# A change to a kernel

A Trainium2 kernel in raw Bass. Each change is traced through the code before it is run; then its result is given, and at the end why.

## The inputs

From the reference program:

~~~python
D_MODEL = 1024
BATCH = 1
SEQ = 256
DEPTH = 2
CONV_CH = D_MODEL // 2
CONV_WIDTH = 31
SB_HEADS = 8
SB_HEAD_DIM = 64
SB_WIDTH = SB_HEADS * SB_HEAD_DIM
Q_BLOCK = 128
EV_IN = 2 * CONV_CH + 3 * SB_WIDTH
EV_OUT_IN = CONV_CH + SB_WIDTH
LRU_WIDTH = D_MODEL
LRU_BLOCKS = 8
LRU_BLOCK_SIZE = LRU_WIDTH // LRU_BLOCKS
LRU_CONV_WIDTH = 4
LRU_C = 8.0
N_GROUPS = 4
EXPERTS_PER_GROUP = 4
N_EXPERTS = N_GROUPS * EXPERTS_PER_GROUP
TOP_K = 2
GROUP_SCORE_K = 2
D_FF_EXPERT = 512
MOE_BLOCK = 128
N_EVEN = (DEPTH + 1) // 2
N_ODD = DEPTH // 2
EPS = 1e-6
GRID_W = 64
CTX_LEN = 256
HEAD_DIM = 64
BLOCK = 128
WINDOW = 128
A_HEADS = 4
A_KV_HEADS = 2
B_HEADS = 4
B_KV_HEADS = 2
C_HEADS = 8
C_Q_RANK = 256
C_KV_RANK = 128
C_NOPE_DIM = 64
C_ROPE_DIM = 32
C_V_DIM = 64
D_MIX = (A_HEADS + B_HEADS) * HEAD_DIM + C_HEADS * C_V_DIM
D_FF = 4 * D_MODEL
ROPE_THETA = 10000.0
NORM_EPS = 1e-6
NEG_INF = -1e30
DEEPNORM_ALPHA = (2 * DEPTH) ** 0.25
DEEPNORM_BETA = (8 * DEPTH) ** -0.25
def setup_inputs(seed=0):
    out = dict(first_inputs(seed))
    for name, value in second_inputs(seed + 1).items():
        if name != "x":
            out[name + "_2"] = value
    return out
def setup_inputs(seed=0):
    import zlib
    import numpy as np
    out = dict(_drawn_inputs(seed))
    spreads = {}
    factors = {'ev_dw_b': 3.266,
     'ev_ln_g': 3.429,
     'ev_ln_b': 5.492,
     'ev_q_g': 2.865,
     'ev_k_g': 4.342,
     'od_conv_b': 2.675,
     'od_rg_b': 8.0,
     'od_ig_b': 4.665,
     'ctx_2': 6.501,
     'c_ctx_2': 2.748,
     'b_mod_2': 7.107,
     'sink_a_2': 64.0,
     'q_norm_b_2': 8.0,
     'k_norm_b_2': 8.0,
     'mla_q_norm_2': 8.0,
     'mla_kv_norm_2': 8.0,
     'w_uq_2': 5.377,
     'w_uk_2': 5.838}
    for name, (base, spread) in spreads.items():
        noise = np.random.default_rng([zlib.crc32(name.encode()), seed]).standard_normal(out[name].shape)
        drawn = base * np.exp(spread * noise) if base else spread * noise
        out[name] = __import__('jax').numpy.asarray(drawn.astype(out[name].dtype))
    for name, factor in factors.items():
        out[name] = (out[name] * factor).astype(out[name].dtype)
    return out
~~~

## The kernel

This version passes the check below. Parts that the changes do not touch are left out, as marked.

~~~python
import math
from collections import deque
from contextlib import ExitStack
import numpy as np
import concourse.bass as bass
from concourse import mybir
P = 128
CW = 2048
NSLOT = 8
NCHUNK = 24 * 4 + 1 + 14 + 13 + 2 * 96 + 2 * 44
CAP = 128
EPS = 1e-6
# ... lines 13 to 30 left out
NH = 2 * NR
# ... lines 32 to 103 left out
        self.at, self.end, self.real, self.had = {}, {}, False, {}
# ... lines 105 to 108 left out
        assert self.real or key not in self.at
        self.at[key] = (e, self.n[e])
        return self.sem[e]
    def pe(self, *key):
        return self._name("pe", key)
    def dve(self, *key):
        return self._name("dve", key)
    def act(self, *key):
        return self._name("act", key)
# ... lines 118 to 123 left out
    def wait_ge(self, eng, *key):
        if self.real:
            self._ge(eng, *self.at[key])
# ... lines 127 to 133 left out
class Rota:
    def __init__(self, banks, before=None):
        self.banks, self.i, self.of = banks, 0, {}
        self.held = dict(before.held) if before else {}
    def take(self, *key):
        self.put(self.banks[self.i % len(self.banks)], *key)
        self.i += 1
    def put(self, b, *key):
        self.of[key] = (b, self.held.get(b))
        self.held[b] = key
F32, R = mybir.dt.float32, mybir.dt.float32r
ALU, ACT, AX = mybir.AluOpType, mybir.ActivationFunctionType, mybir.AxisListType
MUL, ADD, MAX, MIN, SUB = ALU.mult, ALU.add, ALU.max, ALU.min, ALU.subtract
# ... lines 147 to 150 left out
def k8(ap, n):
    return ap.rearrange("p (k n) -> p k n", n=n)
def bc(ap, n):
    return ap.unsqueeze(1).broadcast_to([ap.shape[0], n, ap.shape[1]])
def build(nc, d):
    plan, freed = [], []
    with ExitStack() as ctx:
# ... lines 158 to 170 left out
        bank = [ctx.enter_context(nc.psum_tensor(f"bank{i}", [P, 512], F32)) for i in range(8)]
# ... lines 172 to 181 left out
        XX = k8(XXt[:, :], 512)
        HH = k8(HHt[:, :], 512)
        X1, H1, O1 = XX[:, :, 0:256], HH[:, :, 0:256], HH[:, :, 256:512]
# ... lines 185 to 189 left out
        def con_(name, rows=slice(0, P), a=0, b=None):
# ... lines 191 to 214 left out
        def ring_of(key):
            return ring[slot_of[key]]
        def loaded(eng, key):
            eng.wait_ge(slot_sem[slot_of[key]], 16 * turn_of[key])
# ... lines 219 to 226 left out
        def bank_of(pe, st, rota, *key):
            b, before = rota.of[key]
            if before is not None:
                st.wait_ge(pe, "evicted", before)
            return bank[b]
# ... lines 232 to 273 left out
        class Behind:
# ... lines 275 to 278 left out
            def begin(self, dve):
                M, g, _ = self.at(0)
                M.dve_zero(dve, g)
# ... lines 282 to 285 left out
            def pe(self, pe, i):
                M, g, k = self.at(i)
                if k < 8:
                    M.pe_chunk(pe, g, k)
                elif k == 9:
                    M.pe_turn(pe, g, self.rows)
            def act(self, act, i):
                M, g, k = self.at(i)
                if k == 8:
                    M.act_rows(act, g, self.rows)
            def dve(self, dve, i):
                M, g, k = self.at(i)
                if k == 9:
                    M.dve_flush(dve, g)
                    if i + 1 < 10 * len(self.thirds):
                        M.wait_mod(dve, g)
                        M, g, _ = self.at(i + 1)
                        M.dve_zero(dve, g)
        class Dotted:
# ... lines 305 to 307 left out
            def begin(self, dve):
                pass
# ... lines 310 to 314 left out
            def pe(self, pe, i):
                pass
            def act(self, act, i):
                if i == self.first - 1:
                    st = self.M.st
                    loaded(act, ("conds",))
                    for q in range(2):
                        t = act.activation(self.cond[q], ring_of(("conds",))[:, 1024 * q:1024 * q + 1024], ACT.Silu)
                    t.then_inc(st.act("used", ("conds",)), 1)
            def dve(self, dve, i):
                i -= self.first
                if 0 <= i < 24:
                    M, st, key = self.M, self.M.st, (self.which, self.l, i)
                    loaded(dve, key)
                    st.wait_ge(dve, "used", ("conds",))
                    w = k8(ring_of(key), 1024)
                    before = ("column", 2 * i - 1, M.n((i - 1) // 8) - 1) if i else None
                    for a in range(2):
                        for q in range(M.n(i // 8)):
                            j = 2 * i + a
                            if before:
                                st.wait_ge(dve, *before)
                            t = dve.tensor_tensor_reduce(self.prod, w[:, a, :], self.cond[q], 1.0, par_(M.bias, j), MUL, ADD, M.mod[:, j, q:q + 1])
                            before = ("column", j, q)
                            t.then_inc(st.dve(*before), 1)
                    st.at["used", key] = st.at["mod", i // 8] = st.at[before]
# ... lines 341 to 352 left out
            def pe(self, pe):
                st = self.st
                for i in self.early:
                    self.bg.pe(pe, i)
                if self.summed is None:
                    for k in range(8):
                        st.wait_ge(pe, "square", k)
                        t = pe.matmul(self.sum, ones, sqw[:, k, :], start=k == 0, stop=k == 7)
                    t.then_inc(st.pe("sum"), 1)
                for i in self.late:
                    self.bg.pe(pe, i)
            def act(self, act, wait_x=None):
                st = self.st
                if self.summed is None:
                    for k in range(8):
                        wait_x(act, k)
                        act.activation(sqw[:, k, :], X1[:, k, :], ACT.Square).then_inc(st.act("square", k), 1)
                self.summed.wait_ge(act, "sum") if self.summed else st.wait_ge(act, "sum")
                act.activation(std, self.sum, ACT.Sqrt, scale=1.0 / 1024, bias=EPS).then_inc(st.act("root"), 1)
                if self.bg:
                    for i in (*self.early, *self.late):
                        self.bg.act(act, i)
                st.wait_ge(act, "m1")
                for g in sorted(set(self.need)):
                    self.M.wait_mod(act, g)
                for k in range(0, 8, 2):
                    st.wait_ge(act, "n", k)
                    act.activation(H1[:, k, :], sqw[:, k, :], ACT.Identity, scale=m1t[:, k:k + 1],
                                   bias=self.M.mod[:, self.s0 + k, 0:1]).then_inc(st.act("h", k), 1)
# ... lines 382 to 406 left out
            def wait_h(self, eng):
                for k in range(8):
                    self.st.wait_ge(eng, "h", k)
        class First:
# ... lines 411 to 417 left out
            def pe(self, pe):
                st = self.st
                start.wait_ge(pe, "cond")
                for k in range(8):
                    t = pe.matmul(bank[4 + k // 4][:, P * (k % 4):P * (k % 4) + P], condt[:, k:k + 1].broadcast_to([P, P]), ident, start=True, stop=True)
                t.then_inc(st.pe("conditions"), 1)
                for k in range(8):
                    st.wait_ge(pe, "square", k)
                    t = pe.matmul(bank[6][:, 0:256], ones, sqw[:, k, :], start=k == 0, stop=k == 7)
                t.then_inc(st.pe("sum"), 1)
            def act(self, act):
                st = self.st
                st.wait_ge(act, "conditions")
                for i in range(2):
                    t = act.activation(self.cond[:, 512 * i:512 * i + 512], bank[4 + i][:, :], ACT.Copy)
                t.then_inc(st.act("conditions at hand"), 1)
                act.wait_ge(s_x, 16)
                for k in range(8):
                    act.activation(sqw[:, k, :], X1[:, k, :], ACT.Square).then_inc(st.act("square", k), 1)
                st.wait_ge(act, "sum")
                act.activation(std, bank[6][:, 0:256], ACT.Sqrt, scale=1.0 / 1024, bias=EPS).then_inc(st.act("root"), 1)
                for k in range(8):
                    st.wait_ge(act, "n", k)
                    st.wait_ge(act, "m1", k)
                    act.activation(H1[:, k, :], sqw[:, k, :], ACT.Identity, scale=m1t[:, k:k + 1], bias=self.M.mod[:, k, 0:1]).then_inc(st.act("h", k), 1)
# ... lines 443 to 456 left out
            def dve(self, dve):
                st = self.st
                for j in range(2):
                    dve.memset(bank[j][:, :], 0.0).then_inc(st.dve("zero", j), 1)
                st.wait_ge(dve, "conditions at hand")
                self.dot(dve, 0)
                self.dot(dve, 1)
                st.wait_ge(dve, "root")
                dve.reciprocal(rst, std).then_inc(st.dve("rs"), 1)
                st.wait_ge(dve, "rs")
                for k in range(8):
                    dve.tensor_tensor(sqw[:, k, :], X1[:, k, :], rst, MUL).then_inc(st.dve("n", k), 1)
                self.gain(dve, 0)
                self.gain(dve, 1)
                for c in range(2, 8):
                    self.dot(dve, c)
                    self.gain(dve, c)
                st.wait_ge(dve, "m1", 7)
        class Even:
# ... lines 476 to 500 left out
            def steps(self, i):
# ... lines 502 to 504 left out
            def pe(self, pe, norm):
                st = self.st
                first = [bank_of(pe, st, self.ro, "p", j) for j in range(2)]
                for k in range(8):
                    for j, b in enumerate(first):
                        key = ("evin", j)
                        norm.st.wait_ge(pe, "zero", j)
                        loaded(pe, key)
                        norm.st.wait_ge(pe, "h", k)
# ... lines 514 to 582 left out
                st.wait_ge(pe, "centred squares")
# ... lines 584 to 590 left out
            def pv(self, j):
                return bank[self.ro.of["p", j][0]][:, :].rearrange("p (m n) -> p m n", m=2)
            def act(self, act):
                st = self.st
                for j in (2, 3):
                    st.wait_ge(act, "used", ("evin", j))
                    act.activation(self.sg[:, 2 * (j - 2):2 * (j - 2) + 2, :], self.pv(j), ACT.Sigmoid).then_inc(st.act("evicted", ("p", j)), 1)
                for j in range(4, 8):
# ... lines 599 to 601 left out
                    act.activation(self.sq(j), self.pv(j), ACT.Square).then_inc(st.act("square", j), 1)
# ... lines 603 to 606 left out
                for j in (8, 9):
                    self.bg.act(act, j)
                    st.wait_ge(act, "used", ("evin", j))
                    act.activation(self.vt[:, :, 256 * (j - 8):256 * (j - 8) + 256], self.pv(j), ACT.Copy).then_inc(st.act("evicted", ("p", j)), 1)
                for i in range(12):
# ... lines 612 to 627 left out
                    if i >= 4 and i % 2:
# ... lines 629 to 631 left out
                        act.activation(O1[:, 4 + c, :], bank[self.o.of["o", c][0]][:, 0:256], ACT.Copy).then_inc(st.act("evicted", ("o", c)), 1)
# ... lines 633 to 635 left out
                act.activation(sqw[:, 0:4, :], self.cv, ACT.Square).then_inc(st.act("centred squares"), 1)
# ... lines 637 to 639 left out
                for c in range(4):
                    act.activation(O1[:, c, :], self.cv[:, c, :], ACT.Silu, scale=par_("lng", c), bias=par_("lnb", c)).then_inc(st.act("u", c), 1)
# ... lines 642 to 678 left out
            def dve(self, dve):
# ... lines 680 to 711 left out
                for i in range(12):
# ... lines 713 to 717 left out
                        dve.scalar_tensor_tensor(out=s, in0=z[:, 0:384], scalar=0.0, in1=self.az[i % 3], op0=MAX, op1=ADD).then_inc(st.dve("evicted", ("z", i)), 1)
# ... lines 719 to 731 left out
                    for s in self.steps(i):
# ... lines 733 to 737 left out
                dve.tensor_tensor(cv, cv, bc(mu, 4), SUB).then_inc(st.dve("centred"), 1)
                st.wait_ge(dve, "root")
                st.wait_ge(dve, "centred")
                dve.reciprocal(mu, std).then_inc(st.dve("r"), 1)
                st.wait_ge(dve, "r")
# ... lines 743 to 752 stand in the diff
                self.ro = Rota(list(range(6)))
# ... lines 754 to 767 stand in the diff
                    loaded(pe, key)
                    for m in range(2):
# ... lines 770 to 778 stand in the diff
                st, mod = self.st, self.M.mod
# ... lines 780 to 792 stand in the diff
            def act(self, act):
                for j in range(4):
                    self.bg.act(act, self.first + j)
            def wait_ge(self, eng, key):
                self.st.wait_ge(eng, key)
        class Moe:
            def __init__(self, l, bg, M, first, n):
                self.l, self.st, self.more, self.bg, self.M, self.next = l, stage(f"moe{l}"), stage(f"more{l}"), bg, M, None
                self.steps = range(first - 4, first), range(first, first + n), range(first + n, 10 * len(bg.thirds))
                wk, at = area(MW)
                self.rows = [k8(f_(work[:, 0:2048]), 1024), k8(halves["HH"][:, :].bitcast(F32), 512)]
                self.rowsr = [k8(r_(work[:, 0:2048]), 1024), k8(halves["HH"][:, :], 512)]
                self.sl = work[:, 2048:2560]
                self.sc, self.bi, self.top, self.sel, self.gate, self.mask, self.pq = [wk(32) for _ in range(7)]
# ... lines 807 to 822 left out
                perm, both, rows, prod = self.yg[0][:, 0:16 * NH], self.yg[0][:, 384:640], self.yg[0][0:1, 640:640 + 16 * NH], self.yg[1][:, 0:32 * NH]
# ... lines 824 to 891 left out
            def split_act(self, act, *which):
                st, n = self.st, len(self.high)
                for i in which:
                    key, nth = self.w[i], self.nth[i]
                    loaded(act, key)
                    if nth >= n:
                        st.wait_ge(act, "used", self.w[self.cut[nth - n]])
                    act.activation(self.high_of(i), k8(ring_of(key), 256), ACT.Copy).then_inc(st.act("high", i), 1)
            def split_dve(self, dve, *which):
                st = self.st
                for i in which:
                    w = ring_of(self.w[i])
                    st.wait_ge(dve, "high", i)
                    dve.tensor_tensor(k8(r_(w), 256), k8(w, 256), self.high_of(i).bitcast(F32), SUB).then_inc(st.dve("low", i), 1)
# ... lines 906 to 990 left out
            def pe(self, pe, norm):
                st = self.st
                rw = k8(par_("rw", 0, 128), 16)
                for t2 in range(2):
                    for k in range(8):
                        norm.st.wait_ge(pe, "h", k)
                        t = pe.matmul(bank[4][:, 16 * t2:16 * t2 + 16], H1[:, k, P * t2:P * t2 + P], rw[:, k, :], start=k == 0, stop=k == 7)
                t.then_inc(st.pe("logits"), 1)
                for i in range(4):
# ... lines 1000 to 1003 left out
                    t.then_inc(st.pe("rows", i), 1)
# ... lines 1005 to 1019 left out
                for i in range(4):
                    st.wait_ge(pe, "evicted", ("rows", i))
# ... lines 1022 to 1054 left out
            def pe_more(self, pe):
# ... lines 1056 to 1058 left out
                for i in range(4):
                    self.st.wait_ge(pe, "evicted", ("rows", i))
# ... lines 1061 to 1098 left out
            def act_spread(self, act, st, ro, e, pt, g):
# ... lines 1100 to 1105 left out
                act.activation(r_(pt), b[:, 0:256], ACT.Copy).then_inc(st.act("PT", e), 1)
# ... lines 1107 to 1116 left out
            def act_y(self, act, st, ro, e, j, used, g):
# ... lines 1118 to 1122 left out
                act.activation(r_(self.yg[0][:, c]), bank[ro.of["down", e, j][0]][:, :], ACT.Copy, scale=g[:, 0:1]).then_inc(st.act("yh", e, j), 1)
# ... lines 1124 to 1126 left out
            def act_fill(self, act, p, half, i):
# ... lines 1128 to 1130 left out
                act.activation(to, b, ACT.Copy).then_inc(st.act("evicted", ("fill", p, half, i)), 1)
            def act(self, act):
# ... lines 1133 to 1136 left out
                for i in range(4):
                    a, h = divmod(i, 2)
                    st.wait_ge(act, "rows", i)
                    act.activation(self.rowsr[0][:, a, 512 * h:512 * h + 512], bank[ro.of["rows", i][0]][:, :], ACT.Copy).then_inc(st.act("rows high", i), 1)
# ... lines 1141 to 1151 left out
                for e in range(NR + 1):
                    n = self.ahead(e)
                    if e > 0:
# ... lines 1155 to 1159 left out
                        if self.shared(e - 1):
                            act.activation(self.aT[0], b, ACT.Copy).then_inc(st.act("evicted", ("turn", e - 1)), 1)
                        else:
                            act.activation(r_(self.aT[0]), b, ACT.Copy).then_inc(st.act("ah", e - 1), 1)
# ... lines 1164 to 1236 left out
            def dve_y(self, dve, st, ro, e, j, g):
                c = slice(512 * j, 512 * j + 512)
                st.wait_ge(dve, "yh", e, j)
                dve.scalar_tensor_tensor(out=r_(self.yg[1][:, c]), in0=bank[ro.of["down", e, j][0]][:, :], scalar=g[:, 0:1],
                                         in1=r_(self.yg[0][:, c]).bitcast(F32), op0=MUL, op1=SUB).then_inc(st.dve("evicted", ("down", e, j)), 1)
            def rank_below(self, dve, name, out, v, n, lim):
# ... lines 1243 to 1252 left out
                dve.tensor_tensor(x2, x2, lt, MUL).then_inc(st.dve(name, "first"), 1)
                st.wait_ge(dve, name, "first")
                dve.tensor_tensor(x1, x1, x2, ADD).then_inc(st.dve(name, "both"), 1)
# ... lines 1256 to 1260 left out
            def route(self, dve):
# ... lines 1262 to 1266 left out
                sc, bi, top, sel, gate, mask, pq = self.sc, self.bi, self.top, self.sel, self.gate, self.mask, self.pq
# ... lines 1268 to 1281 left out
                dve.tensor_reduce(den, a2(sel), AX.X, ADD).then_inc(st.dve("den"), 1)
                st.wait_ge(dve, "den")
# ... lines 1284 to 1289 stand in the diff
                self.order(dve)
                less, rank = self.c2[:, 32:48], self.c1[:, 16:32]
                dve.tensor_scalar(less, rank, float(ALONE), float(CAP // 2), ALU.is_ge, MUL).then_inc(st.dve("less"), 1)
                st.wait_ge(dve, "less")
                dve.tensor_tensor(self.c2[0:1, 48:64], bP[0:1, 32:48], less[0:1], ADD).then_inc(st.dve("raised"), 1)
                st.wait_ge(dve, "raised")
# ... lines 1296 to 1301 stand in the diff
                    st.wait_ge(dve, "evicted", ("fill", t // 2, j, q))
                c = slice(P * (t % 2), P * (t % 2) + P)
                high, low = [k8(f_(a), 256)[:, :, c] for a in self.xg[(2 * (t // 2) + j) % 3]]
                dve.tensor_tensor(self.whole(t, j), high, low, ADD).then_inc(st.dve("whole", t, j), 1)
            def order(self, dve):
# ... lines 1307 to 1322 left out
                dve.tensor_tensor(out, out, bc(con_("shift"), 2), SUB).then_inc(st.dve("place halves"), 1)
# ... lines 1324 to 1332 left out
            def order_rows(self, dve):
# ... lines 1334 to 1341 left out
                dve.tensor_copy(cnt[0:1, 20:32].rearrange("p (g x) -> p g x", x=4), q[:, 0:3, 2:6]).then_inc(st.dve("rows by count"), 1)
            def dve(self, dve, end):
                st, ro = self.st, self.ro
                for i in self.steps[0]:
                    self.bg.dve(dve, i)
                self.split_dve(dve, 0, 1)
# ... lines 1348 to 1360 stand in the diff
                self.by_round(dve, self.gate, self.gateh, "gate")
                self.bg.thirds[-1][0].wait_mod(dve, 2)
# ... lines 1363 to 1369 left out
                self.split_dve(dve, 2, 3)
                for e in range(NR + 1):
                    if e > 1:
                        self.dve_y(dve, st, ro, e - 2, 1, self.g[e % 2])
                        self.split_dve(dve, *self.due(e - 1, 5))
                    if e < NR and self.shared(e):
                        self.add_halves(dve, e, 1)
                    if e > 0 and not self.shared(e - 1):
                        st.wait_ge(dve, "ah", e - 1)
                        dve.tensor_tensor(r_(self.aT[1]), bank[ro.of["turn", e - 1][0]][:, :], r_(self.aT[0]).bitcast(F32),
                                          SUB).then_inc(st.dve("evicted", ("turn", e - 1)), 1)
# ... lines 1381 to 1441 left out
        class Odd:
            def __init__(self, bg, first):
                self.st, self.bg, self.steps = stage("odd"), bg, range(first, first + 8)
                wk, _ = area(MW)
                self.xp = k8(wk(8 * 259), 259)
                self.yb, self.xc, self.rr, self.ii, self.th = [k8(wk(2048), 256) for _ in range(5)]
                self.ro = Rota(list(range(7)))
# ... lines 1449 to 1454 stand in the diff
                    self.ro.take("g", n)
                for j in range(4):
                    chunk(self.st, "odin", j)
                    self.ro.take("p", j)
                    bg.plan(self.steps[4 + j])
            def pv(self, j):
                return bank[self.ro.of["p", j][0]][:, :].rearrange("p (m n) -> p m n", m=2)
            def pe_half(self, pe, j):
                st, key = self.st, ("odin", j)
                w = k8(ring_of(key), 256)
                b = bank_of(pe, st, self.ro, "p", j)
                loaded(pe, key)
                for m in range(2):
                    t = mms(pe, b[:, 256 * m:256 * m + 256], [(w[:, k, P * m:P * m + P], H1[:, k, :]) for k in range(8)])
# ... lines 1469 to 1476 stand in the diff
                for n in range(8):
                    b = bank_of(pe, st, self.ro, "g", n)
                    loaded(pe, ("rgig",))
                    st.wait_ge(pe, "xc", n)
                    pe.matmul(b[:, 0:256], w[:, n, :], self.xc[:, n, :], start=True, stop=True)
                    pe.matmul(b[:, 256:512], w[:, 8 + n, :], self.xc[:, n, :], start=True, stop=True).then_inc(st.pe("gates", n), 1)
                st.at["used", ("rgig",)] = st.at["gates", 7]
                for j in range(4):
                    self.pe_half(pe, j)
                    self.bg.pe(pe, self.steps[4 + j])
            def act(self, act):
# ... lines 1488 to 1492 left out
                act.activation(sm(3), sm(2), ACT.Exp, scale=-1.0).then_inc(st.act("e"), 1)
# ... lines 1494 to 1500 stand in the diff
                    b = bank[self.ro.of["g", n][0]]
# ... lines 1502 to 1512 left out
                for j in range(4):
                    st.wait_ge(act, "used", ("odin", j))
                    act.activation(self.yb[:, 2 * j:2 * j + 2, :], self.pv(j), ACT.Gelu_apprx_tanh).then_inc(st.act("evicted", ("p", j)), 1)
            def dve(self, dve):
# ... lines 1517 to 1545 left out
                dve.memset(self.xp[:, :, 0:3], 0.0).then_inc(st.dve("pad"), 1)
                st.wait_ge(dve, "pad")
                xp, xc = self.xp, self.xc
                for n in range(8):
                    st.wait_ge(dve, "evicted", ("p", 4 + n // 2))
                    dve.tensor_scalar(xc[:, n, :], xp[:, n, 0:256], par_("odw", 4 * n), par_("odb", n), MUL, ADD).then_inc(st.dve("tap", n, 0), 1)
# ... lines 1552 to 1559 left out
                for i in self.steps:
# ... lines 1561 to 1572 left out
                for n in range(8):
                    dve.tensor_tensor_scan(xc[:, n, :], self.rr[:, n, :], self.ii[:, n, :], 0.0, MUL, ADD).then_inc(st.dve("scan", n), 1)
# ... lines 1575 to 1583 stand in the diff
                self.st = st = stage(f"mix{l}")
                self.n = 256 if self.last else 512
# ... lines 1586 to 1695 left out
            def split_act(self, act, i):
                if i < 6:
                    st = self.st
                    loaded(act, self.win[i])
                    if i >= 4:
                        st.wait_ge(act, "used", self.win[(0, 2)[i - 4]])
                    act.activation(r_(self.wbuf[i]), ring_of(self.win[i]), ACT.Copy).then_inc(st.act("high", i), 1)
            def split_dve(self, dve, i):
                if i < 6:
                    st = self.st
                    st.wait_ge(dve, "high", i)
                    dve.tensor_tensor(r_(ring_of(self.win[i])), ring_of(self.win[i]), r_(self.wbuf[i]).bitcast(F32), SUB).then_inc(st.dve("low", i), 1)
            def h_slice(self, k, q):
                return slice(512 * k + 256 * q, 512 * k + 256 * q + 256)
            def high_x(self, act, k, q):
                st, c = self.st, self.h_slice(k, q)
                st.wait_ge(act, "h", k, q)
                act.activation(r_(self.X[0][:, c]), self.X[1][:, c], ACT.Copy).then_inc(st.act("xh", k, q), 1)
            def low_x(self, eng, name, k, q):
                st, c = self.st, self.h_slice(k, q)
                st.wait_ge(eng, "xh", k, q)
                eng.tensor_tensor(r_(self.X[1][:, c]), self.X[1][:, c], r_(self.X[0][:, c]).bitcast(F32), SUB).then_inc(name("xl", k, q), 1)
# ... lines 1718 to 1778 left out
            def pe(self, pe):
                st, l, NQ = self.st, self.l, self.n
                self.pe_proj(pe, *[ev[1:] for ev in self.events if ev[0] == "proj" and ev[2] < 2])
                for ev in self.events:
# ... lines 1783 to 1796 left out
                    elif ev[0] == "uk":
# ... lines 1798 to 1801 left out
                        mms(pe, b[0:64, :], [(ring_of(key)[:, 64 * h:64 * h + 64], self.ckv)]).then_inc(st.pe("uk", h), 1)
                    elif ev[0] == "uv":
                        i, key = ev[1], ("ukv", l)
                        b = bank_of(pe, st, self.ro, "uv", i)
                        mms(pe, b[:, :], [(self.ckv[:, P * i:P * i + P], ring_of(key)[:, 512:1024])]).then_inc(st.pe("uv", i), 1)
# ... lines 1807 to 1821 left out
            def pe_scores(self, pe, u):
# ... lines 1823 to 1826 left out
                if h < 8:
                    g, rows = h % 4, slice(64 * (h % 4 // 2), 64 * (h % 4 // 2) + 64)
# ... lines 1829 to 1869 left out
            def act_part(self, act, name, part):
# ... lines 1871 to 1875 left out
                if part == 0:
# ... lines 1877 to 1886 left out
                    elif name == "kr":
                        rr = slice(64, 96)
                        act.activation(self.kr[rr, :], b[rr, :], ACT.Copy).then_inc(st.act("copied", name), 1)
# ... lines 1890 to 2045 left out
            def dve(self, dve):
                st, l = self.st, self.l
                dve.tensor_scalar(small[:, 0:1], par_(f"qn{l}"), 0.125, None, MUL).then_inc(st.dve("gq"), 1)
                for ev in self.events:
# ... lines 2050 to 2058 left out
                    elif ev[0] == "rot":
# ... lines 2060 to 2062 left out
                        pv = k8(bank[self.ro.of["rot", h][0]][rr, :], 256)
# ... lines 2064 to 2068 left out
                        dve.tensor_tensor(a2, pv, bc(con_("sin32", rr), 2), MUL).then_inc(st.dve("evicted", ("rot", h)), 1)
# ... lines 2070 to 2106 left out
                        dve.tensor_copy(s[:, 0:n], b[:, 0:n]).then_inc(st.dve("evicted", ("s", u)), 1)
# ... lines 2108 to 2113 left out
        class Ffn:
# ... lines 2115 to 2157 left out
            def split_act(self, act, i):
                if i < len(self.w):
                    st = self.st
                    loaded(act, self.w[i])
                    if i >= 3:
                        st.wait_ge(act, "used", self.w[i - 3])
                    act.activation(r_(self.buf[i % 3]), ring_of(self.w[i]), ACT.Copy).then_inc(st.act("high", i), 1)
            def split_dve(self, dve, i):
                if i < len(self.w):
                    st = self.st
                    st.wait_ge(dve, "high", i)
                    dve.tensor_tensor(r_(ring_of(self.w[i])), ring_of(self.w[i]), r_(self.buf[i % 3]).bitcast(F32), SUB).then_inc(st.dve("low", i), 1)
# ... lines 2170 to 2241 left out
            def pe_fc2(self, pe, f, j, i):
# ... lines 2243 to 2245 left out
                for m in range(4):
                    o, c = 4 * j + m, slice(P * m, P * m + P)
                    b = bank_of(pe, st, self.ro, "fc2", f, o)
# ... lines 2249 to 2255 left out
            def act_norm(self, act, v):
                st, n = self.st, self.n
# ... lines 2258 to 2265 stand in the diff
                st, n, mod = self.st, self.n, self.M.mod
                for k in range(8):
                    c = slice(512 * k, 512 * k + n)
                    self.mix.st.wait_end(act, "dve", "pe")
                    act.activation(r_(self.O[0][:, c]), self.O[1][:, c], ACT.Copy).then_inc(st.act("oh", k), 1)
                for o in range(8):
# ... lines 2272 to 2274 left out
                    for q in range(self.nq):
                        c = slice(256 * q, 256 * q + 256)
                        t = act.activation(self.tmp[o % 2][:, c], bank[self.ro.of["out", o][0]][:, c], ACT.Copy, scale=mod[:, 16 + o, q:q + 1])
# ... lines 2278 to 2283 stand in the diff
                    c = slice(512 * k, 512 * k + n)
                    st.wait_ge(act, "h", k)
                    act.activation(r_(self.X[0][:, c]), self.X[1][:, c], ACT.Copy).then_inc(st.act("xh", k), 1)
                    act.activation(XX[:, k, 0:n], XX[:, k, 0:n], ACT.Identity, scale=self.ga[:, k:k + 1], bias=self.ba[:, k:k + 1]).then_inc(st.act("a", k), 1)
                i = 4
                for name, f in self.mix.order:
                    for j in range(2):
                        if i == 4:
                            self.split_act(act, 6)
# ... lines 2293 to 2295 left out
                        if i > 4:
                            self.split_act(act, i + 2)
                        if not self.last and s < 30:
# ... lines 2299 to 2310 left out
            def act_relu(self, act, f, m):
# ... lines 2312 to 2322 left out
                act.activation(r_(self.Fs[f % 2][0][:, c]), s[:, 0:n], ACT.Copy).then_inc(st.act("fh", f, m), 1)
            def dve_norm(self, dve, v):
# ... lines 2325 to 2328 left out
                for k in range(8):
                    dve.tensor_tensor(XX[:, k, 0:n], XX[:, k, 0:n], self.mu[:, 0:n], SUB).then_inc(st.dve("centred", v, k), 1)
# ... lines 2331 to 2340 stand in the diff
            def dve_affine(self, dve):
                st, l, nq, mod = self.st, self.l, self.nq, self.M.mod
# ... lines 2343 to 2355 left out
            def dve(self, dve):
                st, n, mod = self.st, self.n, self.M.mod
                for k in range(8):
                    c = slice(512 * k, 512 * k + n)
                    st.wait_ge(dve, "oh", k)
                    dve.tensor_tensor(r_(self.O[1][:, c]), self.O[1][:, c], r_(self.O[0][:, c]).bitcast(F32), SUB).then_inc(st.dve("ol", k), 1)
                for o in range(8):
                    st.wait_ge(dve, "evicted", ("out", o))
# ... lines 2364 to 2369 stand in the diff
                    dve.tensor_tensor(XX[:, k, 0:n], XX[:, k, 0:n], self.rs[:, 0:n], MUL).then_inc(st.dve("normed", 0, k), 1)
                    if k > 0:
# ... lines 2372 to 2379 left out
                for name, f in self.mix.order:
                    for j in range(2):
                        if i == 4:
                            self.split_dve(dve, 6)
# ... lines 2384 to 2414 left out
            def dve_square(self, dve, f, m):
# ... lines 2416 to 2421 left out
                dve.tensor_tensor(r_(self.Fs[f % 2][1][:, c]), s[:, 0:n], r_(self.Fs[f % 2][0][:, c]).bitcast(F32), SUB).then_inc(st.dve("fl", f, m), 1)
# ... lines 2423 to 2434 left out
            def low_x(self, dve, k):
                st, c = self.st, slice(512 * k, 512 * k + self.n)
                st.wait_ge(dve, "xh", k)
                dve.tensor_tensor(r_(self.X[1][:, c]), self.X[1][:, c], r_(self.X[0][:, c]).bitcast(F32), SUB).then_inc(st.dve("xl", k), 1)
        even_st = stage("even")
        norm0 = First(mods[0], even_st)
        first = Behind(spare, (mods[0], 1), (mods[0], 2), (mods[1], 0), (mods[1], 1), (mods[1], 2))
        even = Even(first, even_st)
        out0 = Out("out0", "evout", mods[0], first, 38)
# ... lines 2444 to 2447 left out
        odd = Odd(second, 4)
        out1 = Out("out1", "odout", mods[1], second, 12)
# ... lines 2450 to 2468 left out
        def weights_of(sp, key):
# ... lines 2470 to 2472 left out
            if moe.st.real and key == ("w1", key[1], ROUNDS[1][0], 0):
                moe.st.wait_ge(sp, "rows by count")
# ... lines 2475 to 2479 left out
        def sync_program(sp):
            sp.dma_start(par[:, :], d["par"]).then_inc(s_par, 16)
            sp.dma_start(con[:, 0:256], d["con"][:, 0:256]).then_inc(s_ones, 16)
            for i, key in enumerate(plan):
# ... lines 2484 to 2494 left out
                if key == moe1.spare_first:
                    odd.st.wait_ge(sp, "b")
                sp.dma_start(ring_of(key), d["ws"][weights_of(sp, key)]).then_inc(slot_sem[slot_of[key]], 16)
# ... lines 2498 to 2501 left out
            sp.wait_ge(s_out, 32)
        def tensor_program(pe):
# ... lines 2504 to 2515 stand in the diff
            ffn0.pe(pe)
            mix1.pe(pe)
            ffn1.pe(pe)
        def scalar_program(act):
# ... lines 2520 to 2523 left out
            even.act(act)
            out0.act(act)
# ... lines 2526 to 2528 left out
            odd.act(act)
# ... lines 2530 to 2570 left out
        for st in stages.values():
# ... lines 2572 to 2588 left out
    return sorted(place, key=place.get)
# ... lines 2590 to 2647 left out
    for i, key in enumerate(plan):
# ... lines 2649 to 2703 left out
~~~

## The check

Each version is built for the chip and then run in the instruction-level simulator with its race detector on. The run must end, and the outputs must be finite and agree with the reference within bounds. A version can fail by a data race, a semaphore race, a deadlock, NaN or inf, wrong values, a read of memory that it has not written, or a refusal by the build. The simulator fills memory that was never written with NaN and refuses most reads of bytes that still belong to an earlier tile.

## Change 1, to the kernel above

~~~diff
--- before.py
+++ after.py
@@ -743,10 +743,8 @@
                 dve.tensor_tensor(cv, cv, bc(mu, 4), MUL).then_inc(st.dve("normed"), 1)
                 for s in range(34, 38):
                     self.bg.dve(dve, s)
-            def wait_o(self, eng):
-                for c in range(4):
-                    self.st.wait_ge(eng, "u", c)
-                    self.st.wait_ge(eng, "evicted", ("o", c))
+            def wait_row(self, eng, k):
+                self.st.wait_ge(eng, *(("u", k) if k < 4 else ("evicted", ("o", k - 4))))
         class Out:
             def __init__(self, name, key, M, bg, first):
                 self.st, self.key, self.M, self.bg, self.first = stage(name), key, M, bg, first
@@ -754,14 +752,29 @@
                 for j in range(4):
                     chunk(self.st, key, j)
                     self.ro.take("p", j)
+                    if j < 2:
+                        self.ro.take("q", j)
                     bg.plan(first + j)
-            def pe(self, pe, wait_src):
+            def name(self, j, m):
+                return ("q" if j < 2 and m else "p", j)
+            def pe(self, pe, rows, wait_row):
                 st = self.st
                 def squares(m):
                     st.wait_ge(pe, "square", m)
                     return pe.matmul(bank[6][:, 0:256], ones, sqw[:, m, :], start=m == 0, stop=m == 7)
-                wait_src(pe)
-                for j in range(4):
+                for k in rows:
+                    wait_row(pe, k)
+                    for j in range(2):
+                        key = (self.key, j)
+                        loaded(pe, key)
+                        for m in range(2):
+                            b = bank_of(pe, st, self.ro, *self.name(j, m))
+                            t = pe.matmul(b[:, 256 * m:256 * m + 256], k8(ring_of(key), 256)[:, k, P * m:P * m + P], O1[:, k, :], start=k == rows[0], stop=k == rows[7])
+                        if k == rows[7]:
+                            t.then_inc(st.pe("used", key), 1)
+                self.bg.pe(pe, self.first)
+                self.bg.pe(pe, self.first + 1)
+                for j in range(2, 4):
                     key = (self.key, j)
                     w = k8(ring_of(key), 256)
                     b = bank_of(pe, st, self.ro, "p", j)
@@ -770,9 +783,8 @@
                         t = mms(pe, b[:, 256 * m:256 * m + 256], [(w[:, k, P * m:P * m + P], O1[:, k, :]) for k in range(8)])
                     t.then_inc(st.pe("used", key), 1)
                     self.bg.pe(pe, self.first + j)
-                    if j > 0:
-                        squares(2 * j - 2)
-                        squares(2 * j - 1)
+                    for m in range(2) if j == 2 else range(2, 6):
+                        squares(m)
                 squares(6)
                 squares(7).then_inc(st.pe("sum"), 1)
             def dve(self, dve):
@@ -780,13 +792,11 @@
                 for j in range(4):
                     self.M.wait_mod(dve, 1)
                     st.wait_ge(dve, "used", (self.key, j))
-                    b = bank[self.ro.of["p", j][0]]
                     for m in range(2):
-                        o = 2 * j + m
+                        o, b = 2 * j + m, bank[self.ro.of[self.name(j, m)][0]]
                         dve.scalar_tensor_tensor(out=X1[:, o, :], in0=b[:, 256 * m:256 * m + 256], scalar=mod[:, 16 + o, 0:1], in1=X1[:, o, :],
                                                  op0=MUL, op1=ADD).then_inc(st.dve("x", o), 1)
-                        if m == 1:
-                            st.at["evicted", ("p", j)] = st.at["x", o]
+                        st.at["evicted", self.name(j, m)] = st.at["x", o]
                         st.wait_ge(dve, "x", o)
                         dve.tensor_tensor(sqw[:, o, :], X1[:, o, :], X1[:, o, :], MUL).then_inc(st.dve("square", o), 1)
                     self.bg.dve(dve, self.first + j)
@@ -1284,6 +1294,7 @@
                 dve.reciprocal(rden, den).then_inc(st.dve("rden"), 1)
                 st.wait_ge(dve, "rden")
                 dve.tensor_tensor(a2(gate), a2(sel), rden.unsqueeze(2).broadcast_to([P, 2, 16]), MUL).then_inc(st.dve("gates"), 1)
+                self.low_rows(dve)
                 bP = bank[5]
                 st.wait_ge(dve, "ranks")
                 dve.scalar_tensor_tensor(out=pq, in0=bP[:, 0:32], scalar=1.0, in1=mask, op0=ADD, op1=MUL).then_inc(st.dve("places"), 1)
@@ -1296,6 +1307,15 @@
                 dve.tensor_reduce(den[0:1, 0:1], self.c2[0:1, 48:64], AX.X, MAX).then_inc(st.dve("most"), 1)
                 st.wait_ge(dve, "most")
                 dve.tensor_copy(cnt[0:1, 0:4], den[0:1, 0:1].broadcast_to([1, 4])).then_inc(st.dve("counts"), 1)
+            def low_rows(self, dve):
+                st = self.st
+                st.wait_ge(dve, "rows", 3)
+                for i in range(4):
+                    a, h = divmod(i, 2)
+                    b = 4 * a + 2 * h
+                    st.wait_ge(dve, "rows high", i)
+                    dve.tensor_tensor(self.rowsr[1][:, b:b + 2, 0:256], k8(bank[self.ro.of["rows", i][0]][:, :], 256),
+                                      k8(self.rows[0][:, a, 512 * h:512 * h + 512], 256), SUB).then_inc(st.dve("evicted", ("rows", i)), 1)
             def add_halves(self, dve, t, j):
                 st = self.st
                 for q in range(4):
@@ -1348,13 +1368,6 @@
                 self.route(dve)
                 reg = self.load_count(dve)
                 self.pick(dve, 0)
-                st.wait_ge(dve, "rows", 3)
-                for i in range(4):
-                    a, h = divmod(i, 2)
-                    b = 4 * a + 2 * h
-                    st.wait_ge(dve, "rows high", i)
-                    dve.tensor_tensor(self.rowsr[1][:, b:b + 2, 0:256], k8(bank[ro.of["rows", i][0]][:, :], 256),
-                                      k8(self.rows[0][:, a, 512 * h:512 * h + 512], 256), SUB).then_inc(st.dve("evicted", ("rows", i)), 1)
                 for i in (*self.steps[1], *self.steps[2]):
                     self.bg.dve(dve, i)
                 self.order_rows(dve)
@@ -1449,6 +1462,8 @@
                 for j in range(4, 8):
                     chunk(self.st, "odin", j)
                     self.ro.take("p", j)
+                    if j < 6:
+                        self.ro.take("q", j)
                     bg.plan(self.steps[j - 4])
                 chunk(self.st, "rgig")
                 for n in range(8):
@@ -1469,8 +1484,19 @@
                 t.then_inc(st.pe("used", key), 1)
             def pe(self, pe, norm):
                 st = self.st
-                norm.wait_h(pe)
-                for j in range(4, 8):
+                for k in range(8):
+                    norm.st.wait_ge(pe, "h", k)
+                    for j in (4, 5):
+                        key = ("odin", j)
+                        loaded(pe, key)
+                        for m in range(2):
+                            b = bank_of(pe, st, self.ro, "pq"[m], j)
+                            t = pe.matmul(b[:, 256 * m:256 * m + 256], k8(ring_of(key), 256)[:, k, P * m:P * m + P], H1[:, k, :], start=k == 0, stop=k == 7)
+                        if k == 7:
+                            t.then_inc(st.pe("used", key), 1)
+                self.bg.pe(pe, self.steps[0])
+                self.bg.pe(pe, self.steps[1])
+                for j in range(6, 8):
                     self.pe_half(pe, j)
                     self.bg.pe(pe, self.steps[j - 4])
                 w = k8(ring_of(("rgig",)), 128)
@@ -1494,7 +1520,11 @@
                 for j in range(4, 8):
                     c = 2 * (j % 4)
                     st.wait_ge(act, "used", ("odin", j))
-                    act.activation(self.xp[:, c:c + 2, 3:259], self.pv(j), ACT.Copy).then_inc(st.act("evicted", ("p", j)), 1)
+                    if j < 6:
+                        act.activation(self.xp[:, c + 1, 3:259], bank[self.ro.of["q", j][0]][:, 256:512], ACT.Copy).then_inc(st.act("evicted", ("q", j)), 1)
+                        act.activation(self.xp[:, c, 3:259], bank[self.ro.of["p", j][0]][:, 0:256], ACT.Copy).then_inc(st.act("evicted", ("p", j)), 1)
+                    else:
+                        act.activation(self.xp[:, c:c + 2, 3:259], self.pv(j), ACT.Copy).then_inc(st.act("evicted", ("p", j)), 1)
                 for i in self.steps:
                     self.bg.act(act, i)
                 for n in range(8):
@@ -1575,9 +1605,8 @@
                     st.wait_ge(dve, "scan", n)
                     st.wait_ge(dve, "evicted", ("p", n // 2))
                     dve.tensor_tensor(O1[:, n, :], xc[:, n, :], self.yb[:, n, :], MUL).then_inc(st.dve("o", n), 1)
-            def wait_o(self, eng):
-                for n in range(8):
-                    self.st.wait_ge(eng, "o", n)
+            def wait_row(self, eng, k):
+                self.st.wait_ge(eng, "o", k)
         class Mix:
             def __init__(self, l, M, bg):
                 self.l, self.last, self.M, self.bg = l, l == 1, M, bg
@@ -2258,8 +2287,6 @@
                 for k in range(8):
                     st.wait_ge(act, "centred", v, k)
                     act.activation(self.dev[:, k, 0:n], XX[:, k, 0:n], ACT.Square).then_inc(st.act("square of", v, k), 1)
-                if v == 0:
-                    self.split_act(act, 5)
                 st.wait_ge(act, "var", v)
                 act.activation(self.mu[:, 0:n], bank[self.ro.of["var", v][0]][:, 0:n], ACT.Sqrt, scale=1.0 / 1024, bias=EPS).then_inc(st.act("evicted", ("var", v)), 1)
             def act(self, act):
@@ -2278,6 +2305,8 @@
                     t.then_inc(st.act("evicted", ("out", o)), 1)
                     if o % 2 and o < 7:
                         self.split_act(act, 2 + o // 2)
+                    if o == 6:
+                        self.split_act(act, 5)
                 self.act_norm(act, 0)
                 s = 0
                 for k in range(8):
@@ -2331,10 +2360,8 @@
                     for j in {5: (2,), 6: (4,), 7: (6,)}.get(k, ()):
                         st.wait_ge(dve, "square of", v, j + 1)
                         dve.tensor_tensor(self.dev[:, j, 0:n], self.dev[:, j, 0:n], self.dev[:, j + 1, 0:n], ADD).then_inc(st.dve("dev", v, j), 1)
-                if v == 0:
-                    self.split_dve(dve, 5)
-                    if not self.last:
-                        self.bg.begin(dve)
+                if v == 0 and not self.last:
+                    self.bg.begin(dve)
                 st.wait_ge(dve, "evicted", ("var", v))
                 dve.reciprocal(self.rs[:, 0:n], self.mu[:, 0:n]).then_inc(st.dve("rs", v), 1)
                 st.wait_ge(dve, "rs", v)
@@ -2364,6 +2391,8 @@
                     dve.scalar_tensor_tensor(out=XX[:, o, 0:n], in0=XX[:, o, 0:n], scalar=ALPHA, in1=self.tmp[o % 2][:, 0:n], op0=MUL, op1=ADD).then_inc(st.dve("res", 0, o), 1)
                     if o % 2 and o < 7:
                         self.split_dve(dve, 2 + o // 2)
+                    if o == 6:
+                        self.split_dve(dve, 5)
                 self.dve_norm(dve, 0)
                 st.wait_ge(dve, "gh")
                 for k in range(8):
@@ -2504,12 +2533,12 @@
             pe.wait_ge(s_ones, 16)
             norm0.pe(pe)
             even.pe(pe, norm0)
-            out0.pe(pe, even.wait_o)
+            out0.pe(pe, (4, 5, 6, 7, 0, 1, 2, 3), even.wait_row)
             norm1.pe(pe)
             moe0.pe(pe, norm1)
             norm2.pe(pe)
             odd.pe(pe, norm2)
-            out1.pe(pe, odd.wait_o)
+            out1.pe(pe, range(8), odd.wait_row)
             norm3.pe(pe)
             moe1.pe(pe, norm3)
             mix0.pe(pe)
~~~

### Trace

1. The diff in its order.
 - Even: `wait_o` becomes `wait_row(eng, k)`, with one wait per row.
 - Out init: `ro` additionally takes ("q", j) for j < 2, from banks 0 to 5.
 - Out.pe: the two first chunks run row by row into four banks. Background steps and squares are regrouped.
 - Out.dve: bank chosen per half; `evicted` recorded per half.
 - Moe: the `rows` subtraction moves into `low_rows`, called from `route`.
 - Odd init, pe, act: "q" banks for chunks 4 and 5, seven-bank rota, row-wise matmuls, split evictions.
 - Odd: `wait_row` waits on ("o", k) alone.
 - Ffn: split 5 moves to o == 6 on both engines.
 - tensor_program: row orders (4..7, 0..3) and range(8).

2. Accumulation groups in Out. `start=k == rows[0], stop=k == rows[7]` with j in 0, 1 and m in 0, 1. The takes give p0→0, q0→1, p1→2, q1→3, p2→4, p3→5. Could interleaved groups clear each other's bits? The Trainium skill's PSUM page says a first matmul clears the whole 2 KiB bank on its quadrants. The four open groups sit in four banks, m=0 in columns 0:256 and m=1 in columns 256:512 of another bank, so none clears another. For out0, row 4 starts and row 3 stops; for out1, 0 starts and 7 stops. Chunks 2 and 3 do m=0 wholly, then m=1, in one bank; a completed sum is not accumulated again.

3. Squares. j=2 issues 0, 1; j=3 issues 2..5; then 6, 7. Each occurs once, start at 0 and stop at 7. DVE makes square 4, 5 after `used` of chunk 2, which PE signals before j=3. Background step 40 of out0 may wait on a zeroing that DVE does in step 39, after `used` of chunk 1; that signal precedes it on PE. No cycle appears here.

4. Out.dve names. `st.at["evicted", self.name(j, m)] = st.at["x", o]`: j=0 gives p0 at x 0 and q0 at x 1; j=2 gives p2 at x 4, overwritten by x 5. Keys match those taken. Closed.

5. Out0 against Even. Row 4 waits only ("evicted", ("o", 0)). Could o 1..3 still be in banks 0 to 3 unread? Even.pe waits `"centred squares"`, which ACT signals after its loop over i, hence after the o evictions at i = 5, 7, 9, 11. The ACT counter is one in-order count, so those are done. The bank that receives the final variance, read by the ACT square root, is in lines left out (584 to 590). Row 4 does not wait for that read, but nothing can be settled from it.

6. Odd's rota by hand, `Rota(list(range(7)))`: p4→0, q4→1, p5→2, q5→3, p6→4, p7→5, g0→6, g1→0, g2→1, g3→2, g4→3, g5→4, g6→5, g7→6, p0→0, p1→1, p2→2, p3→3. Inside Odd each reuse waits through `bank_of`: p1 waits the eviction of g2, and so on. Evictions of chunk 4: ACT copies q4 (columns 256:512 to row c+1), then p4 (columns 0:256 to row c). DVE waits `("p", 4 + n // 2)`, later on the same engine, so both rows are covered.

7. Out1 after Odd. Out builds its own rota with no `before`, so `held` is empty and `bank_of` issues no wait in p0, q0, p1, q1. The only guard on banks 0 to 3 is then `wait_row(pe, 0)`, that is ("o", 0). Does ("o", 0) imply that ACT has read Odd's banks 0 to 3? The reads are `act.activation(self.yb[:, 2 * j:2 * j + 2, :], self.pv(j), ACT.Gelu_apprx_tanh)`, for j = 0..3, in banks 0, 1, 2, 3.

8. DVE before o 0: scan 0, `st.wait_ge(dve, "scan", n)`, `st.wait_ge(dve, "evicted", ("p", n // 2))` with n=0, then the multiply. That orders only the Gelu of bank 0. The Gelu of bank 1 comes next on ACT and is not waited for until n=2. PE, after o 0, goes to j=0, m=1: a start matmul into bank 1, columns 256:512. Odd's p1 sum in bank 1, both halves, is still to be read by ACT. Likewise m=0 of j=1 writes bank 2 and m=1 of j=1 writes bank 3 while p2 and p3 are pending.

9. Could another path order them? PE's own last items in Odd are `pe_half(pe, 3)` and background step 11. `pe_half` for p3 waits the eviction of its previous holder g4, earlier on ACT. ACT runs its background steps before the Gelu loop, and DVE runs `for i in self.steps` before the scans, so a background wait of step 11 would point at work ahead of the Gelus. `loaded` waits on a DMA for a chunk of out1; with eight slots its slot's former user may be an odin chunk, whose `used` is a PE signal, not an ACT read. No printed wait reaches the Gelu of p1.

10. Was it covered before? The removed `wait_o` waited ("o", 0..7), hence evicted p0..p3, before any out matmul. The row-wise form drops this for banks 1 to 3. The PSUM page also says that a TensorE write and a ScalarE read in one bank and quadrant at once is a collision. So the pair is both an unordered write after read and a bank conflict.

11. Moe. `low_rows` waits ("rows", 3) and ("rows high", i). PE issues logits, then the rows, before its later waits on `evicted rows`; where `ranks` is issued is in lines left out, but DVE formerly waited on it earlier, and the masks it needs precede `low_rows`. Writing rowsr[1], which is HH, is after rows 3, the last printed read of H1 there. No fault is shown.

12. Ffn. Split 5 on ACT waits `used` of w[2]; PE reaches output 6 only after output chunk 2 (outputs 4, 5), and buf 5 % 3 = 2 matches. DVE split 5 waits high 5, signalled by ACT after the eviction of out 6. Both engines keep the order 4, 5, 6. Closed.

13. Weighing. Step 8 stands on printed lines: out1's first row writes banks 1, 2 and 3 with only bank 0's eviction ordered. The unseen variance bank in step 5 is merely possible and would give the same class. No deadlock or build refusal was found. The forecast is a data race on PSUM between PE in out1 and the ACT Gelu reads of Odd.

Verdict before the run: it fails with a data race (chance of passing: 7 in 100).

### Result

The version failed with a data race.

~~~text
PsumBankConflict: PSUM bank conflict (core 0): PE WRITE(bank1) and the earlier Activation READ(bank1) both use PSUM bank 1, partitions 0-31, and nothing orders them: the earlier instruction is Activation instruction #276 and engine PE is only synchronized with Activation instructions through #275.
Prior Instruction I-19198 : ACT Activation wait:S[s_odd_pe]>=14 out=[dt.float32@work_set+5144:[[24640, 128], [1, 512]]] in=[dt.float32@bank1_set:[[512, 128], [1, 512]], 0, 1, 0] func=ActivationFunctionType.Gelu_apprx_tanh  update:S[s_odd_act]++1
Current Instruction I-5936 :  PE Matmult out=[dt.float32@bank1_set+256:[[512, 128], [1, 256]]] in=[dt.float32@HH_set+256:[[4096, 128], [1, 256]], dt.float32@ring5_set+128:[[2048, 128], [1, 128]]] start_tensor_calc=True stop_tensor_calc=False tile_size=(128, 128) tile_position=(0, 0) 
~~~

## Trying a fix

Steps 7 to 9 found this fault. The current PE `Matmult` at `bank1_set+256` is out1's first-row write into q0; the prior `Gelu_apprx_tanh`, Activation instruction #276 reading bank 1, evicts Odd's p1. PE knows Activation only through #275. Odd's `wait_row` must supply the missing evictions; ("p", 3) covers p1 to p3.

~~~diff
--- before.py
+++ after.py
@@ -1607,4 +1607,6 @@
                     dve.tensor_tensor(O1[:, n, :], xc[:, n, :], self.yb[:, n, :], MUL).then_inc(st.dve("o", n), 1)
             def wait_row(self, eng, k):
+                if k == 0:
+                    self.st.wait_ge(eng, "evicted", ("p", 3))
                 self.st.wait_ge(eng, "o", k)
         class Mix:
~~~

The wait on ("p", 3) counts ACT's last Gelu, so all earlier ACT reads of banks 0 to 5 are ordered before out1's matmuls. Its inputs come from PE work already issued, so no cycle arises, and rows 1 to 7 still go row by row. The run reached out1, so out0's like start probably holds. The remaining risk is what was not yet reached: moe1 and the moved split 5 of Ffn, whose buffers rest partly on left-out lines. Chance of passing: 85 in 100.

The patched version passed the check.

The pass bears out the missing order and the absence of a cycle; the patched version was not run on a chip. The patch cures the fault, since banks 1 to 3 are all written in row 0. It gives up the overlap of out1's row 0 with the Gelus of p1 to p3. "must supply" is too strong: the line `self.ro = Rota(list(range(6)))` in Out could also be mended, with another bank order and matching waits. The forecast's doubt on Ffn is in part a guess at left-out lines.

## Why change 1 failed

By the Trainium skill's PSUM page, a TensorE write and a ScalarE read in one bank and quadrant at the same time are a collision, and reads can return wrong data. Before the change `wait_o` waited ("o", 0) to ("o", 7), which covers p0 to p3. A chip could be harmed too (not run): PE may overwrite p1's second half before it is read.

The trace in hindsight. The forecast was right. Step 8 decided it: "a start matmul into bank 1, columns 256:512" while p1 is unread. Steps 6, 7 and 10 recount correctly. One side step is false: step 11 has "after rows 3, the last printed read of H1 there", but the last printed read of H1 is the logits matmul; the operands of the rows matmuls are left out. Step 1 also lists Odd's seven-bank rota among the changes, but `Rota(list(range(7)))` already stands in the kernel before the change; nothing later rests on that. Steps 5, 11 and 12 rest in part on left-out lines. The patched version keeps out0's banks and the moves in Moe and Ffn, so the simulator settles those doubts for itself only. The further overlaps of step 8, banks 2 and 3, were not reported, and the added wait orders them as well.

To carry over. When a wait for all rows is split into one wait per row, list every PSUM bank that the next stage's matmuls write, and where each is first written. For each, find the wait before that write that covers the bank's last reader in the previous stage, above all where a new bank rota starts with no record of earlier holders.
